# Transformer block: retention, latent attention, merged projection, MLP and norms

A Trainium2 kernel in Tile, and a series of changes to it. Each change is traced through the code, then its result is given.

The kernel runs one block over 256 tokens of width 2048: retention heads, latent attention, a merged output projection, an MLP and a final normalisation. Most fp32 operands are split into a high and a low float32r part, and PE adds three products per block pair; many weight blocks go through `Seven`, which replaces eight block products by seven with combinations made on VectorE, and many others through `Eight`. Weights pass from DMA into `raw` or `sraw` tiles, are split by ScalarE and VectorE into pairs, and are then used by PE; `stream` walks a list of parts and `after(n)` runs side work between them. Large activations share six `act16` slots, and the two PSUM pools `pmm` and `pat` have four banks each. Inside `manual_schedule` the listed engines keep the order of the code; slots follow from each tile's first write and last use, and semaphores from the accesses that conflict.

## The inputs

The reference program's inputs, by name, type and shape:

~~~text
x: float32 [1, 256, 2048]
positions: int32 [1, 256]
norm_mix_g: float32 [1, 2048]
w_in: float32 [1, 2048, 11328]
ret_norm_g: float32 [1, 2048]
w_ret_o: float32 [1, 2048, 2048]
q_a_norm_g: float32 [1, 512]
w_q_b: float32 [1, 512, 3072]
kv_a_norm_g: float32 [1, 512]
w_kv_b: float32 [1, 512, 4096]
w_mla_o: float32 [1, 2048, 2048]
w_out: float32 [1, 2048, 2048]
norm_mlp_g: float32 [1, 2048]
w_up: float32 [1, 2048, 8192]
w_down: float32 [1, 8192, 2048]
norm_f_g: float32 [2048]
~~~

## The kernel

This version passes the check below. Parts that the changes do not touch are left out, as marked.

~~~python
import itertools
import math
from contextlib import ExitStack
import numpy as np
import concourse.bass as bass
import concourse.bacc as bacc
import concourse.tile as tile
from concourse import mybir
from concourse._compat import with_exitstack
from concourse.bass_utils import run_bass_kernel_spmd
F32 = mybir.dt.float32
F32R = mybir.dt.float32r
BF16 = mybir.dt.bfloat16
I32 = mybir.dt.int32
AF = mybir.ActivationFunctionType
ALU = mybir.AluOpType
P = 128
S = 256
D = 2048
KT = D // P
LORA = 512
LT = LORA // P
RH = 8
MH = 16
CHUNK = 64
DFF = 8192
FT = DFF // P
SU = 3
SJ = KT // 2
ST = SU * 1024 // P
EARLY, LATE = 6, 2
AHEAD = 4
PAIRED = 6
MAKE = 9, 2 * EARLY + 18
SUMS = (4, 7, 10), (0, 1, 2)
MANUAL = {getattr(mybir.EngineType, n) for n in ('Activation', 'DVE', 'PE', 'SP', 'Pool')}
SSF = 68
DP = FT // 2
KP = KT // 2
XC = 2, 10
EARLIES = 7, 15, 60
SEVEN = {"rg": ((2, 4, 5),), "rv": ((2, 4, 5), (2, 4, 5)), "gr": ((1, 3, 5, 6), (2, 4, 5)), "yr": ((2, 4, 5), (2, 4, 5)), "gm": ((3, 5, 6), (2, 4, 5))}
DS = (3, 6, 8, 11, 13, 16, 18, 20, 22, 24, 27), (3, 5, 7, 9, 11, 13, 15, 17, 19, 21, 23, 25, 27)
MADE, MERGE, MORDER = 5, 1, ((8, 4), (8, 5), (7, 0), (8, 6), (7, 1), (7, 2), (7, 3), (8, 7))
FINAL, FORDER, FSETS, HEAD, MAKE0 = (4, 5), (0, 1, 2, 3, 6, 4, 5, 7), 8, 3, 35
WHOLE = (14, 17, 20, 23, 26, 30, 31, 8, 9, 10, 11)
EVERY = 3
FETCH = 3, 6, 10, 13, 16
KEPT = 3
MORE = 3
EPS = 1e-6
QK_SCALE = float(192.0 ** -0.5)
LOWEST = -3.4e38
WARM = 8
MASKED = -3.0e38
MAGIC = 12582912.0
# ... lines 57 to 60 left out
PI_F = 3.1415925
V_MIX, V_RET, V_QA, V_KV, V_MLP, V_INV = 0, 16, 32, 36, 40, 56
N_VEC = 60
FIRSTS = 6
XN = (9, 13)
ANGLES = (0,) * 6 + (2,) * 8 + (0, 0)
FILL = 1, 1, 1, 1, 1, 1, 1, 1
LEAD = S + FIRSTS * P
C_ID, C_MASK = 0, 128
N_CONST = 512
# ... lines 71 to 78 left out
def _rope_cols():
# ... lines 80 to 83 left out
    c[:, 0] = np.tile(inv64, 2)
    c[:, 1] = np.tile(inv32, 4)
# ... lines 86 to 100 left out
def block_kernel(ctx: ExitStack, tc: tile.TileContext, A):
    nc = tc.nc
    V, SC, G, PE = nc.vector, nc.scalar, nc.gpsimd, nc.tensor
    act = ctx.enter_context(tc.tile_pool(name="act", bufs=6))
    wp = ctx.enter_context(tc.tile_pool(name="wp", bufs=3))
    cp = ctx.enter_context(tc.tile_pool(name="cp", bufs=1))
    pmm = ctx.enter_context(tc.tile_pool(name="pmm", bufs=4, space=bass.MemoryType.PSUM))
    pat = ctx.enter_context(tc.tile_pool(name="pat", bufs=4, space=bass.MemoryType.PSUM))
    def big(name, dt=F32, shape=(P, KT, S)):
        return act.tile(list(shape), dt, tag="act16", name=name)
    class Pair:
        def __init__(self, name):
            self.t = [big(f"{name}{i}", F32R, (P, KT // 2, 2, S)) for i in range(2)]
        def both(self, k):
            return self.t[k // 8][:, k % 8].rearrange("p j n -> p (j n)")
        def hi(self, k, sl=slice(None)):
            return self.t[k // 8][:, k % 8, 0, sl]
        def lo(self, k, sl=slice(None)):
            return self.t[k // 8][:, k % 8, 1, sl]
        def span(self, k, n):
            b = self.t[k // 8][:, k % 8 : k % 8 + n]
            return b[:, :, 0], b[:, :, 1]
    class Lora:
        def __init__(self, t):
            self.t = t
        def both(self, k):
            return self.t[:, k].rearrange("p j n -> p (j n)")
        def hi(self, k, sl=slice(None)):
            return self.t[:, k, 0, sl]
        def lo(self, k, sl=slice(None)):
            return self.t[:, k, 1, sl]
    def mmps(name):
        return pmm.tile([P, 512], F32, tag="mm", name=name)
    def atps(name):
        return pat.tile([P, 512], F32, tag="at", name=name)
    uid = [0]
    def wtile(kind, shape):
        uid[0] += 1
        dt, bufs = (F32, 5) if kind == "raw" else (F32R, 4)
        return wp.tile(shape, dt, tag=kind, bufs=bufs, name=f"{kind}{uid[0]}")
# ... lines 141 to 149 left out
    HK = KT // 2
# ... lines 151 to 188 left out
    PRODUCTS = ((3, 0, 0), (4, 0, 1), (2, 1, 0), (5, 1, 1), (6, 2, 0), (1, 2, 1), (7, 3, 0))
    def combine(pair, j, o, pool=None):
        n = o.shape[1]
        if pool:
            x, q = (
                pool.tile([P, n, 2, 2, P], F32, tag=f"mix{i}", bufs=1, name=f"mix{i}{uid[0]}_{j}") for i in range(2)
            )
            q = q.rearrange("p j k t n -> p j (k t) n")
        else:
            x, q = wtile("raw", [P, n, 2, 2, P]), wtile("raw", [P, n, 4, P])
        hi, lo = pair.span(2 * j, 2 * n)
        V.tensor_tensor(
            out=x.rearrange("p j k t n -> p (j k) (t n)"), in0=hi.bitcast(F32), in1=lo.bitcast(F32), op=ALU.add
        )
        a11, a12, a21, a22 = (x[:, :, k, t] for t in range(2) for k in range(2))
        a2, a5, a6, a4 = (q[:, :, f] for f in range(4))
        yield
        V.tensor_tensor(out=a2, in0=a11, in1=a12, op=ALU.subtract)
        V.tensor_tensor(out=a5, in0=a11, in1=a21, op=ALU.subtract)
        yield
        V.tensor_tensor(out=a6, in0=a2, in1=a21, op=ALU.subtract)
        V.tensor_tensor(out=a4, in0=a6, in1=a22, op=ALU.add)
        yield
        split(o[:, :, 0], o[:, :, 1], q)
    class Combos:
        FORM = {2: 0, 5: 1, 6: 2, 4: 3}
        RAW = {1: (1, 0), 3: (0, 1), 7: (1, 1)}
# ... lines 216 to 229 left out
    env = {}
    def rings(pool, more, sraw, forms, big=None):
        slot[0] = -1
        env.update(pool=pool, more=more, sraw=sraw, forms=forms, big=big)
    def pair(shape):
# ... lines 235 to 242 left out
        return [
            pool.tile(shape, F32R, tag=f"more{kind}", bufs=more, name=f"more{kind}{uid[0]}_{slot[0]}")
            for kind in ("hi", "lo")
        ]
    class Step:
# ... lines 248 to 250 left out
        def load(self, part):
            if part:
                return
            self.rb = wtile("raw", [P, 2, 512])
            if env["sraw"]:
                self.ra = env["pool"].tile([P, 2, 512], F32, tag="sraw", bufs=2, name=f"sraw{uid[0]}")
            else:
                self.ra = wtile("raw", [P, 2, 512])
            nc.sync.dma_start(self.ra, self.src[:, :2])
            nc.sync.dma_start(self.rb, self.src[:, 2:])
            forms = env["forms"]
            self.fa, self.fb = (forms[:, (2 * self.j + i) % forms.shape[1]] for i in range(2))
        def prep(self, part):
            if part == 0:
                V.tensor_tensor(
                    out=self.fa, in0=self.rb[:, 1:].to_broadcast([P, 2, 512]), in1=self.ra, op=ALU.add
                )
                self.middle()
            r = (self.ra, self.fa, self.fb, self.rb[:, :1])[part]
            hi, lo = pair([P, r.shape[1], 512])
            split(hi, lo, r)
            self.ws[part] = hi, lo
            if part == 0:
                V.tensor_tensor(out=self.fb[:, 0], in0=self.fa[:, 0], in1=self.ra[:, 1], op=ALU.add)
                V.tensor_tensor(out=self.fb[:, 1], in0=self.fb[:, 0], in1=self.rb[:, 0], op=ALU.add)
        def middle(self):
            pass
        def mm(self, part):
            if part == 0 and self.j == 0:
                self.qs.update({f: (mmps if f in (3, 4, 2, 5) else atps)(f"zs{uid[0]}{f}") for f in (3, 4, 2, 5, 6, 1, 7)})
            if part == 1:
                self.between()
            hi, lo = self.ws.pop(part)
            first, last = self.j == 0, self.j == SJ - 1
            for f, i, o in PRODUCTS:
                if i == part:
                    ah, al = self.x.get(f, self.j)
                    q = self.qs[f]
                    PE.matmul(q, ah, hi[:, o], start=first, stop=False)
                    PE.matmul(q, al, hi[:, o], start=False, stop=False)
                    PE.matmul(q, ah, lo[:, o], start=False, stop=last)
            if part == 3 and last:
                self.end()
    ROLE = {(0, 0): 0, (0, 1): 1, (1, 0): 4, (1, 1): 7}
# ... lines 295 to 312 left out
    class Tokens:
        def __init__(self, pair, j, sets):
            self.pair, self.j, self.sets = pair, j, sets
        direct = False
        def load(self):
            pass
# ... lines 319 to 327 left out
    class Eight:
        def __init__(self, banks, src, h, into=None):
            self.banks, self.src, self.h, self.into, self.raw, self.ws = banks, src, h, into, {}, {}
        def load(self, part):
            if part == self.h.direct:
                self.h.load()
            self.raw[part] = wtile("raw", [P, 2, 512])
            nc.sync.dma_start(self.raw[part], self.src[:, 1:3] if part else self.src[:, 0::3])
        def prep(self, part):
            if part == 0:
                self.h.prep()
            if self.into:
                if part == 0:
                    self.over = big(f"over{uid[0]}", F32R, (P, 2, 2, 2, 512))
                hi, lo = self.over[:, part, 0], self.over[:, part, 1]
            else:
                hi, lo = pair([P, 2, 512])
            split(hi, lo, self.raw.pop(part))
            self.ws[part] = hi, lo
# ... lines 347 to 350 left out
        def mm(self, part):
            for t in range(2):
                for c in range(2):
                    self.add(part, t, c)
            self.ws.pop(part)
            self.after(part)
        def after(self, part):
            pass
    class Seven(Step):
# ... lines 360 to 362 left out
        def load(self, part):
            if part == 0:
                self.h.load()
            super().load(part)
        def prep(self, part):
            if part == 0:
                self.h.mix()
                self.h.prep()
            super().prep(part)
        def middle(self):
            self.h.cut()
        def mm(self, part):
            hi, lo = self.ws.pop(part)
            for f, i, o in PRODUCTS:
                if i == part:
                    self.banks.add(f, self.h.get(f), (hi[:, o], lo[:, o]))
            if part == 3 and self.end:
                self.end()
# ... lines 381 to 401 left out
    def stream(parts, after):
        loaded = prepped = 0
        for n, (it, h) in enumerate(parts):
# ... lines 405 to 413 left out
            soon(n)
    def product(parts, name, src, x, sets, tmp, at, done, order):
        count = sum(isinstance(p, Seven) for p, h in parts if h == 0)
        for half in range(len(at)):
# ... lines 418 to 461 left out
    def join(out, ps):
        t = rope_pool.tile([P, S], F32, tag="join", bufs=2, name="join")
        SC.copy(t, ps[:, S:])
        V.tensor_tensor(out=out, in0=ps[:, :S], in1=t, op=ALU.add)
    def joined(ps):
        t = rope_pool.tile([P, S], F32, tag="val", bufs=2, name="val")
        join(t, ps)
        return t
    def split(hi, lo, val, scale=None):
        if scale is None:
            SC.copy(hi, val)
            V.tensor_tensor(out=lo, in0=val, in1=hi.bitcast(F32), op=ALU.subtract)
        else:
            SC.activation(hi, val, AF.Copy, scale=scale)
            V.scalar_tensor_tensor(
                lo, in0=val, scalar=scale, in1=hi.bitcast(F32), op0=ALU.mult, op1=ALU.subtract
            )
    ones = cp.tile([P, P], F32, name="ones")
    G.memset(ones, 1.0)
    negh = cp.tile([P, 2], F32, name="negh")
    G.memset(negh, -0.5)
    halfpi = cp.tile([P, 1], F32, name="halfpi")
    G.memset(halfpi, math.pi / 2.0)
    warm = cp.tile([P, 1], F32, name="warm")
    rctx = ExitStack()
    rope_pool = rctx.enter_context(tc.tile_pool(name="rope", bufs=2))
    cold = rope_pool.tile([P, 512], BF16, tag="cold", bufs=1, name="cold")
    V.memset(cold, 0.0)
    xctx = ExitStack()
    xcp = xctx.enter_context(tc.tile_pool(name="xcp", bufs=1))
    xc = xcp.tile([P, 3, 2, 4, P], F32R, name="xc")
    ictx = ExitStack()
    ip = ictx.enter_context(tc.tile_pool(name="ip", bufs=1))
# ... lines 495 to 499 left out
    lead0 = ip.tile([P, N_VEC + LEAD], F32, name="lead0")
    vec0 = lead0[:, :N_VEC]
    x = Pair("x")
    posi = ip.tile([P, S], I32, name="posi")
    xn = ip.tile([P, 2, D], F32, name="xn")
    ssx = ip.tile([P, 2], F32, name="ssx")
    con = cp.tile([P, N_CONST], F32, name="con")
# ... lines 507 to 509 left out
    vec = cp.tile([P, N_VEC], F32, name="vec")
    posf = ip.tile([P, S], F32, name="posf")
    turned = [[ip.tile([P, S], F32, name=f"{n}{j}") for n in ("ang", "kk")] for j in range(2)]
# ... lines 513 to 579 left out
    early = ip.tile([P, FIRSTS, S], F32, name="early")
    for j in range(FIRSTS):
        join(early[:, j], firsts[j])
    rx = cp.tile([P, 2], F32, name="rx")
    rms(rx, ssx, D, 2)
    rr = ip.tile([P, 2, P], F32, name="rr")
# ... lines 586 to 590 left out
    rxb = rope_pool.tile([P, S], F32, tag="rxb", bufs=1, name="rxb")
    V.tensor_copy(rxb, pb[:, :S])
    tabs = []
    def table(j):
        ang, kk = turned[j]
        sgn = vec[:, V_INV + 2 + j : V_INV + 3 + j]
        cos, sin = (
            (ip if j == 0 else rope_pool).tile([P, S], F32, tag=f"{name}{j}", bufs=1, name=f"{name}{j}")
# ... lines 599 to 608 left out
    def rope(out, ps, cos, sin, step):
        n = ps.shape[1]
        tmp = rope_pool.tile([P, n, S], F32, tag="rope", bufs=1, name="rope")
# ... lines 612 to 623 left out
    class Turned:
        def __init__(self, u):
            self.u, self.raw, self.ws = u, {}, {}
        def load(self, part):
            self.raw[part] = wtile("raw", [P, HK, P])
            nc.sync.dma_start(self.raw[part], A["w_rqk"][self.u][:, part * HK : (part + 1) * HK])
        def prep(self, part):
            hi, lo = pair([P, HK, P])
            split(hi, lo, self.raw.pop(part))
            self.ws[part] = hi, lo
        def mm(self, part):
            if part == 0:
                self.ps = atps(f"qk{self.u}")
            w = self.ws.pop(part)
            t_pass1(self.ps, w, x, part * HK, HK, part == 0)
            t_pass2(self.ps, w, x, part * HK, HK, part == 1)
            if part:
                h, i = divmod(self.u, 2)
                if i == 0:
                    vals[h] = rope_pool.tile([P, 2, S], F32, tag="val", bufs=2, name=f"val{h}")
                join(vals[h][:, i], self.ps)
                if i:
                    later.append([1, lambda: rope(qk[:, :, h], vals.pop(h), *tabs[0], 64)])
    vals = {}
    rv = big("rv", shape=(P, 2, D))
    def tokens(out, act):
# ... lines 650 to 653 left out
        return done
    def run(parts, after=lambda n: None):
        with tc.manual_schedule(engines=MANUAL):
            stream(parts, after)
            while later:
                soon(0)
    def room(name, more, sraw, big=None):
        ctx = ExitStack()
        pool = ctx.enter_context(tc.tile_pool(name=name, bufs=1))
        tmp = pool.tile([P, 4, 512], F32, name=f"{name}sums")
        rings(pool, more, sraw, pool.tile([P, 2, 2, 512], F32, name=f"{name}forms"), big)
# ... lines 665 to 675 left out
    def gates(banks, t, c, col):
        if col not in sgs:
            sgs[col] = rp.tile([P, 2, 512], F32, tag="sg", bufs=2, name=f"sg{col}")
# ... lines 679 to 683 left out
    def after(n):
        nonlocal making, rp, lpool
        if n == heads_at:
            ictx.close()
            lpool = lp.enter_context(tc.tile_pool(name="lp", bufs=1))
            rp = rctx2.enter_context(tc.tile_pool(name="rp", bufs=1))
        if n in XC:
            i = 2 * XC.index(n)
            making = combine(x, i, xc[:, i : min(i + 2, 3)], ip)
        next(making, None)
        if n in EARLIES:
            h = EARLIES.index(n)
            rope(qk[:, :, h], early[:, 2 * h : 2 * h + 2], *tabs[0], 64)
# ... lines 697 to 707 left out
    kpe = rope_pool.tile([P, S], F32, tag="kpe", bufs=1, name="kpe")
    def lora_norm(s, parts):
        n = len(parts) // 2
        cn = lpool.tile([P, 2, LORA], F32, name="cn1") if s else None
        cn = [
            cn[:, t] if s else rope_pool.tile([P, LORA], F32, tag="val", bufs=2, name=f"cn0{t}") for t in range(2)
        ]
        ss = lpool.tile([P, 2, 32], F32, name=f"ss{s}")[:, :, :n]
# ... lines 716 to 720 left out
        r = lpool.tile([P, 64], F32, name=f"rc{s}")[:, :2]
# ... lines 722 to 745 left out
    def compress():
# ... lines 747 to 755 left out
        cns["kn"] = lpool.tile([P, 2, 2, 64], F32, name="kn")
# ... lines 757 to 782 left out
    if True:
        preps, sds, ons = {}, {}, {}
        def ret_gates():
            for g in range(2, RH // 2):
# ... lines 787 to 793 left out
                sgs[g] = rp.tile([P, 2, 512], F32, tag="sg", bufs=2, name=f"sg{g}")
# ... lines 795 to 797 left out
        def ret_prep(h):
            q, k = qk[:, 0, h], qk[:, 1, h]
            qs = rp.tile([P, 2, S], F32R, tag="qs", bufs=2, name=f"qs{h}")
            ks = rp.tile([P, 2, P], F32R, tag="ks", bufs=2, name=f"ks{h}")
            vs = rp.tile([P, 2, 2, S], F32R, tag="vs", bufs=2, name=f"vs{h}")
# ... lines 803 to 805 left out
            dec = rp.tile([P, 256], F32, tag="dec", bufs=2, name=f"dec{h}")
            nc.sync.dma_start(dec, A["dec"][:, h])
            preps[h] = qs, ks, vs, dec
        def ret_scores(h):
# ... lines 810 to 814 left out
            sd = rp.tile([P, 384], F32, tag="sd", bufs=2, name=f"sd{h}")
            V.tensor_tensor(out=sd[:, :S], in0=pS[:, :S], in1=dec, op=ALU.mult)
            V.tensor_tensor(out=sd[:, S:], in0=pS[:, S:384], in1=dec[:, :P], op=ALU.mult)
            sp = rp.tile([P, 2, 384], F32R, tag="sp", bufs=2, name=f"sp{h}")
            split(sp[:, 0], sp[:, 1], sd)
            sds[h] = sp
        def ret_values(h):
# ... lines 822 to 829 left out
            on = rp.tile([P, 2, S], F32, tag="on", bufs=3, name=f"on{h}")
            mv = rp.tile([P, 2, 2], F32, tag="mv", bufs=2, name=f"mv{h}")
            rs = rp.tile([P, 2], F32, tag="rs", bufs=2, name=f"rsd{h}")
            for t in range(2):
                st = rp.tile([P, 6], F32, tag="st", bufs=2, name=f"st{h}{t}")
# ... lines 835 to 838 left out
            nb = rp.tile([P, 2], F32, tag="nb", bufs=2, name=f"nb{h}")
# ... lines 840 to 882 left out
    yc = kp.tile([P, max(map(len, SEVEN["yr"])), 2, 4, P], F32R, name="yc")
    xd = kp.tile([P, 1, 2, 4, P], F32R, name="xd")
# ... lines 885 to 896 left out
    def after(n):
        nonlocal gm, cc, turning
        if n == 1:
            cns[0] = lora_norm(0, [(t, 0, pcq[t]) for t in range(2)])
        elif n == gm_at:
            cc = big("cc", F32R, shape=(P, 2 * LT, 2, S))
            gm = big("gm", shape=(P, 2, D))
            turning = itertools.chain(lora_turn(1, cns[1]), lora_turn(0, cns[0]))
        if n >= gm_at + 1:
            next(turning, None)
# ... lines 907 to 917 left out
    with ExitStack() as mctx:
        mp = mctx.enter_context(tc.tile_pool(name="mp", bufs=1))
# ... lines 920 to 924 left out
        kfull = mp.tile([P, 2, P], F32, name="kfull")
# ... lines 926 to 936 left out
        def mla_scores(h):
# ... lines 938 to 946 left out
            pr = mp.tile([P, 384], F32, tag="pr", bufs=3, name=f"pr{h}")
            mx = mp.tile([P, 32], F32, tag="mx", bufs=4, name=f"mx{h}")[:, :4]
            parts = (slice(0, P), slice(P, 384))
            for j, sl in enumerate(parts):
                V.tensor_tensor_reduce(
                    pr[:, sl], pS[:, sl], mask[:, sl], QK_SCALE, LOWEST, ALU.add, ALU.max, mx[:, j : j + 1]
                )
            V.tensor_scalar(mx[:, :2], mx[:, :2], -1.0, None, op0=ALU.mult)
            for j, sl in enumerate(parts):
                SC.activation(
                    pr[:, sl], pr[:, sl], AF.Exp, bias=mx[:, j : j + 1],
                    accum_out=mx[:, 2 + j : 3 + j],
                )
            V.reciprocal(mx[:, 2:], mx[:, 2:])
            for j, sl in enumerate(parts):
                SC.activation(pr[:, sl], pr[:, sl], AF.Copy, scale=mx[:, 2 + j : 3 + j])
            probs[h] = pr
        def mla_turn(h):
# ... lines 965 to 968 left out
            pt = mp.tile([P, P], F32, tag="pt", bufs=2, name=f"pt{h}")
            SC.copy(pt, pT[:, S:384])
            pp = mp.tile([P, 2, S], F32R, tag="pp", bufs=2, name=f"pp{h}")
            split(pp[:, 0], pp[:, 1], pT[:, :S])
            probs[h] = pt, pp
        def mla_values(h):
            pt, pp = probs.pop(h)
            vs, v1 = heads[h // 4, "v"]
            if h % 2 == 0:
                outs[h // 2] = atps(f"my{h}")
            pm = outs[h // 2]
            o = (h % 2) * S
# ... lines 981 to 983 left out
            if h % 2 == 1:
                pv = outs.pop(h // 2).rearrange("p (j n) -> p j n", j=2)
                split(*my.span(h - 1, 2), pv)
        cq, ckv = Lora(cc[:, :LT]), Lora(cc[:, LT:])
        def mla_projections(g):
            j0 = 2 * (g % 2)
            raw = rope_pool.tile([P, 2, S], F32, tag="val", bufs=2, name=f"raw{g}")
            for i, ps in lora_pair(A["w_qpe"][g // 2, :, j0 : j0 + 2], cq, g == 0):
                join(raw[:, i], ps)
                if i:
                    pe = mp.tile([P, 2, S], F32, tag="pe", bufs=2, name=f"pe{g}")
                    rope(pe, raw, *tabs[1], 32)
                    pes = vkp[:, 5 + g % 2].rearrange("p (i j n) -> p i j n", i=2, j=2)
                    for j, b in enumerate(sides):
                        SC.copy(pes[b, :, j], pe[b, :, P:])
                        V.tensor_tensor(
                            out=pes[sides[1 - j], :, j],
                            in0=pe[b, :, P:],
                            in1=pes[b, :, j].bitcast(F32),
                            op=ALU.subtract,
                        )
                    for n in range(2):
                        heads[2 * g + n, "pe"] = pe[:, n], pes[:, n]
                yield
            for jj in range(2):
                js = slice(2 * jj, 2 * jj + 2)
                qh = []
                for i, ps in lora_pair(A["w_qn"][g, :, js], cq, g == jj == 0):
                    h = 4 * g + 2 * jj + i
                    q0 = mp.tile([P, S], F32, tag="q0", bufs=6, name=f"q0{h}")
                    qs = mp.tile([P, 2, P], F32R, tag="qs", bufs=6, name=f"qs{h}")
                    join(q0, ps)
                    split(qs[:, 0], qs[:, 1], q0[:, P:])
                    qh.append((q0[:, :P], qs))
                    yield
                for i, ps in lora_pair(A["w_kn"][g, :, js], ckv, g == jj == 0):
                    h = 4 * g + 2 * jj + i
                    k0 = mp.tile([P, S], F32, tag="k0", bufs=6, name=f"k0{h}")
                    ks = mp.tile([P, 2, S], F32R, tag="ks", bufs=6, name=f"ks{h}")
                    join(k0, ps)
                    split(ks[:, 0], ks[:, 1], k0)
                    heads[h] = (*qh[i], k0[:, :P], ks)
                    yield
            pss = [mmps(f"v{g}{t}") for t in range(2)]
            for kh in range(2):
                n_unit(pss, A["w_v"][g, :, 2 * kh : 2 * kh + 2], ckv, 2 * kh, 2, kh == 0, kh == 1)
                yield
            vs = vkp[:, 2 * (g % 2) : 2 * (g % 2) + 2]
            split(vs[:, 0], vs[:, 1], pss[0])
            v1 = mp.tile([P, 512], F32, tag="v1", bufs=2, name=f"v1{g}")
            SC.copy(v1, pss[1])
            heads[g, "v"] = vs, v1
        msets = big("msets", F32R, (P, 4, 2, 4, P))
        mob = [Banks("mo", half, KP, n) for half, n in enumerate((0, 4))]
        def mla_out_begin():
            rings(None, 0, False, None)
            todo = itertools.chain(*(combine(my, 2 * i, msets[:, 2 * i : 2 * i + 2]) for i in range(2)))
            for j in range(6):
                d = Eight(mob[0], A["w_mla_o"][0, j], Tokens(my, j, None))
                for part in range(2):
                    d.load(part)
                    d.prep(part)
                    d.mm(part)
                    if 2 * j + part >= MADE:
                        next(todo, None)
                    yield
            for _ in todo:
                pass
        SLOTS = (
            ((0, 2, 4, 6), (4, 6, 8, 10), (6, 8, 10, 12)),
            ((0, 1, 2, 3), (4, 5, 7, 8), (6, 7, 9, 10)),
        )
        def mla_attention(g):
            plan = {}
            slots = SLOTS[g == 3]
            for fn, when in zip((mla_scores, mla_turn, mla_values), slots):
                for i in range(4):
                    plan.setdefault(when[i], []).append((fn, 4 * g + i))
            for slot in range(max(plan) + 1):
                for fn, h in plan.get(slot, ()):
                    fn(h)
                yield
        def interleave(a, b):
            for _ in a:
                next(b, None)
            for _ in b:
                pass
        for g in range(4):
            interleave(mla_projections(g), mla_attention(g - 1) if g else iter(()))
        interleave(mla_out_begin(), mla_attention(3))
    rctx.close()
    mg = Pair("mg")
    hn = big("hn", shape=(P, 2, D))
    hT = Pair("hT")
    def transposed(name, x, kt, ps):
        pT = ps(name)
        for j in range(2):
            for t in range(2):
                o = j * S + t * P
                PE.transpose(pT[:, o : o + P], x[:, t, (kt + j) * P : (kt + j + 1) * P], ident)
        return pT
    def mlp_turn(c, jj, d, ps=atps):
        kt = 4 * c + 2 * jj
        pT = transposed(f"ht{c}{jj}", hn, kt, ps)
        def cut():
            for j in range(2):
                g = vec[:, V_MLP + kt + j : V_MLP + kt + j + 1]
                split(hT.hi(kt + j), hT.lo(kt + j), pT[:, j * S : (j + 1) * S], scale=g)
        later.append([d, cut])
    def merge_turn(c, jj, ps):
        kt = 4 * c + 2 * jj
        pT = transposed(f"mt{c}{jj}", gm, kt, ps)
        later.append([1, lambda: split(*mg.span(kt, 2), pT.rearrange("p (j n) -> p j n", j=2))])
    zp = ctx.enter_context(tc.tile_pool(name="zp", bufs=1))
    hidd = ctx.enter_context(tc.tile_pool(name="hidd", bufs=1, space=bass.MemoryType.DRAM))
    hc = Combos("hc", hT)
    ssh = cp.tile([P, 2, 4], F32, name="ssh")
    rh2 = cp.tile([P, 2], F32, name="rh2")
    wctx = ExitStack()
    mw = wctx.enter_context(tc.tile_pool(name="mw", bufs=1))
    wsums = mw.tile([P, 4, 512], F32, name="wsums")
    wforms = mw.tile([P, 2, 2, 512], F32, name="wforms")
    wsets = mw.tile([P, 2, 2, 4, P], F32R, name="wsets")
    parts, plan, makings = [], {}, []
    def at(n, fn):
        plan.setdefault(n, []).append(fn)
    def merged(banks, t, c):
        o = (2 * banks.half + c) * 512
# ... lines 1112 to 1119 left out
    def entry(c, t):
        return hn[:, t, c * 512 : (c + 1) * 512]
    def summed(c, t, ps):
        h = entry(c, t)
        V.tensor_tensor(out=h, in0=ps, in1=h, op=ALU.add)
        later.append([0, lambda: SC.activation(ps, h, AF.Square, accum_out=ssh[:, t, c : c + 1])])
    class Chunk:
        def __init__(self, c, m, outs):
            self.c, self.m, self.outs = c, m, outs
        def load(self, part):
            self.raw = wtile("raw", [P, 2, 512])
            k = self.m % 2 * 2
            nc.sync.dma_start(self.raw, A["w_out"][4 * self.c + self.m // 2][:, k : k + 2])
        def prep(self, part):
            self.w = pair([P, 2, 512])
            split(*self.w, self.raw)
        def mm(self, part):
            c, m, outs = self.c, self.m, self.outs
            if m == 0:
                outs.extend(atps(f"wo{c}{t}") for t in range(2))
            for t in range(2):
                n_tile(outs[t], self.w, mg, t, 2 * m, 2, m == 0, m == 7)
            if m == 7:
                later.extend([t * (c == 0), lambda t=t: summed(c, t, outs[t])] for t in range(2))
    def over(banks):
        def fn(part):
            if part:
                for i, (t, c) in enumerate(((0, 0), (1, 0), (0, 1), (1, 1))):
                    later.append([i, lambda t=t, c=c: merged(banks, t, c)])
        return fn
    def in_pairs(banks, src, x, seq, used, then, over):
        count, steps = sum(k == 7 for k, _ in seq), 0
        for k, j in seq:
            h = Tokens(x, j, used)
            if k == 7:
                steps += 1
                def end():
                    sums = partial(banks, wsums)
                    later.extend([d, lambda: next(sums)] for d in range(2))
                    then()
                it = Seven(banks, src[j], h, steps - 1, end if steps == count else None)
                parts.extend((it, part) for part in range(4))
            else:
                it = Eight(banks, src[j], h)
                parts.extend((it, part) for part in range(2))
        if over:
            it.after = over
    def mo_half(half, seq):
        used = [msets[:, i] for i in range(4)]
        in_pairs(mob[half], A["w_mla_o"][half], my, seq, used, lambda: None, over(mob[half]))
    mo_half(0, ((8, 6), (8, 7)))
    base = len(parts)
    mo_half(1, MORDER)
    for i in range(4):
        at(base + MERGE + i, lambda i=i: merge_turn(i // 2, i % 2, mmps))
    base = len(parts)
    def chunks(c):
        outs = []
        parts.extend((Chunk(c, m, outs), 0) for m in range(8))
    def turned_at(n, c, d, ps=atps):
        for jj in range(2):
            at(n + jj, lambda jj=jj: mlp_turn(c, jj, d, ps))
    wob = Banks("wo", 0, KP, len(FINAL))
    def raised():
        def fn(t):
            for c in range(2):
                h, r = entry(2 + c, t), wob.rest[t, c]
                V.tensor_tensor(out=h, in0=h, in1=r, op=ALU.add)
        later.extend([2 + t, lambda t=t: fn(t)] for t in range(2))
    def ended(part):
        if part:
            for i, (c, t) in enumerate(((0, 0), (0, 1), (1, 0), (1, 1))):
                later.append([i, lambda t=t, c=c: summed(2 + c, t, wob.q[ROLE[t, c]])])
    seq = [(7 if j in FINAL else 8, j) for j in FORDER]
    used = {j: wsets[:, i] for i, j in enumerate(FINAL)}
    def final(seq, then):
        return in_pairs(wob, A["w_out_s"], mg, seq, used, raised, then)
    final(seq[:HEAD], None)
    mid = len(parts)
    chunks(0)
    final(seq[HEAD:], ended)
    at(base + 1, lambda: nc.sync.dma_start(hn, A["x"].rearrange("(t p) d -> p t d", p=P)))
    for i in range(4):
        at(base + 3 + i, lambda i=i: merge_turn(2 + i // 2, i % 2, atps))
    at(base + FSETS, lambda: makings.append(combine(mg, FINAL[0], wsets[:, :2])))
    for jj in range(2):
        at(mid + 9, lambda jj=jj: mlp_turn(0, jj, jj + 1))
    at(base + MAKE0, lambda: makings.append(hc.make(0)))
    last = len(parts)
    chunks(1)
    turned_at(last + 3, 2, 1)
    turned_at(last + 4, 3, 1)
    off = len(parts)
    turned_at(off, 1, 0)
    at(off + 2, lambda: makings.append(hc.make(1)))
    def moments():
        for t in range(2):
            V.reduce_sum(rh2[:, t : t + 1], ssh[:, t], axis=mybir.AxisListType.X)
        V.tensor_scalar(rh2, rh2, 1.0 / D, EPS, op0=ALU.mult, op1=ALU.add)
        V.reciprocal(rh2, rh2)
    at(off + 6, moments)
    hid = [
        hidd.tile([P, 2, S], F32, name=f"hid{i}") if i in WHOLE else hidd.tile([P, 2, 2, S], F32, name=f"hid{i}")
# ... lines 1223 to 1225 left out
    def store(pair, t):
# ... lines 1227 to 1229 left out
        d = zd.tile([P, 2, 2, S], F32R, tag="hd", bufs=3, name=f"hd{pair}")
# ... lines 1231 to 1235 left out
    def held(name):
        return zp.tile([P, 2, S], F32, tag="hs", bufs=5, name=name)
# ... lines 1238 to 1243 left out
    class Unit:
        def __init__(self, i, order, between=None):
            self.i, self.order, self.between, self.raw, self.ws = i, order, between, {}, {}
        def load(self, part):
            self.raw[part] = wtile("raw", [P, HK, P])
            k = (part ^ self.order) * HK
            nc.sync.dma_start(self.raw[part], A["w_up"][self.i][:, k : k + HK])
        def prep(self, part):
            hi, lo = pair([P, HK, P])
            split(hi, lo, self.raw.pop(part))
            self.ws[part] = hi, lo
        def mm(self, part):
            if part == 0:
                self.ps = (mmps if self.i < 4 else atps)(f"z{self.i}")
            w = self.ws.pop(part)
            k = (part ^ self.order) * HK
            t_pass1(self.ps, w, hT, k, HK, part == 0)
            t_pass2(self.ps, w, hT, k, HK, part == 1)
            if part:
                self.evict()
            if self.between:
                self.between(part)
# ... lines 1266 to 1308 left out
    whole = [t for t in slots if t[2] == 3]
    room = len(units) - len(whole)
    halves = [t for t in slots if t[2] == 1]
    if room >= 0:
        use = set(whole) | {halves[i * len(halves) // room] for i in range(room)}
    else:
        use = {t for t in whole if t[1] != PAIRED or t[0] >= -room}
    for u in range(SU):
        qs = {}
        for j in range(SJ):
            st = step(u, j, qs)
            for h in range(4):
                parts.append((st, h))
                if (u, j, h) in use:
                    un = Unit(units.pop(0), 0)
                    parts += [(un, 0), (un, 1)]
    assert not units
    for n, i in enumerate(range(FT - ST - LATE, FT - ST)):
        un = Unit(i, 0, drain(((0, 1), (1, 2))[n]))
        parts += [(un, 0), (un, 1)]
    down = len(parts)
    combs, sets = {}, {}
    ssf = cp.tile([P, 2, SSF], F32, name="ssf")
    rf = cp.tile([P, 2], F32, name="rf")
    class Hidden:
        def __init__(self, j):
            self.j = j
            self.direct = j not in WHOLE
        def load(self):
            if self.direct:
                self.t = hp.tile([P, 2, 2, S], F32R, tag="dd", bufs=5, name=f"dd{uid[0]}")
                nc.sync.dma_start(self.t.bitcast(F32), hid[self.j])
            else:
                self.raw = held(f"hl{uid[0]}")
                nc.sync.dma_start(self.raw, hid[self.j])
        def prep(self):
            if not self.direct:
                self.t = hp.tile([P, 2, 2, S], F32R, tag="ds", bufs=2, name=f"ds{uid[0]}")
                split(self.t[:, 0], self.t[:, 1], self.raw)
        def mix(self):
            self.q = None
            if self.j not in sets:
                if self.direct:
                    self.raw = held(f"hl{uid[0]}")
                    V.tensor_tensor(
                        out=self.raw, in0=self.t[:, 0].bitcast(F32), in1=self.t[:, 1].bitcast(F32), op=ALU.add
                    )
                n = len(sets) % len(WHOLE)
                if len(sets) < len(WHOLE) and n % 4 == 0:
                    combs[n // 4] = big(f"comb{n // 4}", F32R, (P, 4, 2, 4, P))
                sets[self.j] = combs[n // 4][:, n % 4]
                self.q = q = held(f"dq{uid[0]}").rearrange("p k (t n) -> p (k t) n", t=2)
                r = self.raw.rearrange("p k (t n) -> p (k t) n", t=2)
                V.tensor_tensor(
                    out=q[:, :2], in0=r[:, :1].to_broadcast([P, 2, P]), in1=r[:, 1:3], op=ALU.subtract
                )
                V.tensor_tensor(out=q[:, 2], in0=q[:, 1], in1=r[:, 1], op=ALU.subtract)
                V.tensor_tensor(out=q[:, 3], in0=q[:, 2], in1=r[:, 3], op=ALU.add)
        def cut(self):
            if self.q is not None:
                split(sets[self.j][:, 0], sets[self.j][:, 1], self.q)
        def block(self, k, t):
            ts = slice(t * P, (t + 1) * P)
            return self.t[:, 0, k, ts], self.t[:, 1, k, ts]
        def get(self, f):
            if f in Combos.RAW:
                return self.block(*Combos.RAW[f])
            i = {5: 0, 2: 1, 6: 2, 4: 3}[f]
            c = sets[self.j]
            return c[:, 0, i], c[:, 1, i]
    class Kept(Eight):
        def mm(self, part):
            pass
        def narrow(self, t, c):
            last = mmps("dnlast")
            for q, cs in ((self.banks.q[ROLE[t, c]], slice(0, 256)), (last, slice(256, 512))):
                own = q is last
                for part, (hi, lo) in self.ws.items():
                    i = c if part else 1 - c
                    ah, al = self.h.block(part, t)
                    q = q[:, :256]
                    PE.matmul(q, ah, hi[:, i, cs], start=own and part == 0, stop=False)
                    PE.matmul(q, ah, lo[:, i, cs], start=False, stop=False)
                    PE.matmul(q, al, hi[:, i, cs], start=False, stop=part == 1)
# ... lines 1393 to 1396 left out
    def fold(half, t, c, p):
        h = residual(half, t, c)
        V.scalar_tensor_tensor(h, in0=p, scalar=rh2[:, t : t + 1], in1=h, op0=ALU.mult, op1=ALU.add)
# ... lines 1400 to 1407 left out
    def scale(t, c):
        h = residual(0, t, c)
        V.tensor_tensor(out=h, in0=h, in1=gt[:, 0, c * 512 : (c + 1) * 512], op=ALU.mult)
    def placed(seven, at):
        s, n = list(seven), [j for j in (*range(ST // 2, DP), *range(ST // 2)) if j not in seven]
        return [(s if m in at else n).pop(0) for m in range(DP)]
    def sums(t, n):
        r = rf[:, t : t + 1]
        if n == 2:
# ... lines 1417 to 1422 left out
    def normalize(t, lo, hi, eng=nc.sync):
# ... lines 1424 to 1428 left out
            V.scalar_tensor_tensor(o, in0=o, scalar=r, in1=gt[:, 0, lo:hi], op0=ALU.mult, op1=ALU.mult)
        eng.dma_start(A["out"][t * P : (t + 1) * P, lo:hi], o)
    both = [Banks("dn", half, DP, len(at)) for half, at in enumerate(DS)]
    extra = [j for j in range(DP) if j not in WHOLE][: len(DS[1]) - len(WHOLE)]
    again = list(WHOLE)
    for i, j in enumerate(extra):
        again.insert(EVERY * (i + 1) - 1, j)
    orders = placed(WHOLE, DS[0]), placed(again, DS[1])
    hooks, kept, count = {}, [], 0
    for half, banks in enumerate(both):
        at = DS[half]
        def end(banks=banks):
            sums = partial(banks, gt[:, 1].rearrange("p (i n) -> p i n", i=4))
            def spread(t):
                for c in range(2):
                    fold(banks.half, t, c, banks.rest[t, c])
            later.extend([2 * d + 1, lambda: next(sums)] for d in range(2))
            later.extend([2 * d + 5, lambda d=d: spread(d)] for d in range(2))
        for m, j in enumerate(orders[half]):
            if half == 0 and m in FETCH:
                hooks[len(parts)] = FETCH.index(m)
            elif half and m == 1:
                hooks[len(parts)] = len(FETCH)
            if m in at:
                st = Seven(banks, A["w_down"][half, j], Hidden(j), count, end if m == max(at) else None)
                parts += [(st, h) for h in range(4)]
                count += 1
            elif half and m >= DP - KEPT:
                kept.append(Kept(banks, A["w_down"][half, j], Hidden(j), m != DP - 2))
                parts += [(kept[-1], h) for h in range(2)]
            else:
                d = Eight(banks, A["w_down"][half, j], Hidden(j))
                parts += [(d, h) for h in range(2)]
    def after(n):
        nonlocal zo, keep, hn2, gt, hp, zd
        for fn in plan.pop(n, ()):
            fn()
        if makings and (n < off + 2 * EARLY or n % 2 == 0):
            if next(makings[0], makings) is makings:
                makings.pop(0)
        if n == off - 1:
            wctx.close()
            zd = zctx.enter_context(tc.tile_pool(name="zd", bufs=1))
            env["forms"] = big("forms", shape=(P, 4, 2, 512))
        if n == down - 8:
            zctx.close()
            hp = ctx.enter_context(tc.tile_pool(name="hp", bufs=1))
        if n == off + 3:
            keep = hidd.tile([P, 2, D], F32, name="hnkeep")
            SC.dma_start(keep, hn)
            zo = big("zo", shape=(P, 2, 4, 512))
        elif n - off in MAKE:
            makings.append(hc.make(2 + MAKE.index(n - off)))
        at = hooks.get(n, -1)
        if at == 0:
            hn2 = big("hn2", shape=(P, 2, D))
            gt = big("gt", shape=(P, 2, D))
        if 0 <= at < 4:
            t, part = at % 2, slice(at // 2 * 1024, at // 2 * 1024 + 1024)
            nc.sync.dma_start(hn2[:, t, part], keep[:, t, part])
        elif at == 4:
            nc.sync.dma_start(gt[:, 0], A["norm_f_g"].partition_broadcast(P))
        elif at == len(FETCH):
            for t in range(2):
                for c in range(2):
                    def one(t=t, c=c):
                        later.append([1, finish(0, t, c, c)])
                    later.append([2 * t + c, one])
                    later.append([6 + 2 * t + c, lambda t=t, c=c: scale(t, c)])
    zo = keep = hn2 = gt = hp = zd = None
    rings(zp, MORE, True, wforms)
    with tc.manual_schedule(engines=MANUAL):
        stream(parts, after)
        assert not later
        for t in range(2):
            for c in range(2):
                for d in kept:
                    if (t, c) == (1, 1) and d is kept[-1]:
                        tail = d.narrow(t, c)
                        continue
# ... lines 1509 to 1543 left out
def _cols(v):
    return np.asarray(v).reshape(-1, P).T
def kernel(x, positions, norm_mix_g, w_in, ret_norm_g, w_ret_o, q_a_norm_g, w_q_b,
# ... lines 1547 to 1590 left out
    A = {
        n: nc.dram_tensor(n, a.shape, mybir.dt.from_np(a.dtype), kind="ExternalInput").ap()
        for n, a in ins.items()
    }
    A["out"] = nc.dram_tensor("out", (S, D), F32, kind="ExternalOutput").ap()
# ... lines 1596 to 1600 left out
~~~

## The check

Each version is built for the chip and then run in the instruction-level simulator with its race detector on. The run must end, and the outputs must be finite and agree with the reference within bounds. A version can fail by a data race (a PSUM bank conflict among them), a semaphore race, a deadlock, NaN or inf, wrong values, a read of memory that it has not written, or a refusal by the build. The simulator fills memory that was never written with NaN and refuses most reads of bytes that still belong to an earlier tile. Tile gives a tile its slot at its first write; tiles of one tag take their slots in the order in which the code first writes them, while other ready work may be reordered; a deadlock over slots is found when the kernel is built.

## Change 1, to the kernel above

~~~diff
--- before.py
+++ after.py
@@ -40,8 +40,8 @@
 XC = 2, 10
 EARLIES = 7, 15, 60
 SEVEN = {"rg": ((2, 4, 5),), "rv": ((2, 4, 5), (2, 4, 5)), "gr": ((1, 3, 5, 6), (2, 4, 5)), "yr": ((2, 4, 5), (2, 4, 5)), "gm": ((3, 5, 6), (2, 4, 5))}
-DS = (3, 6, 8, 11, 13, 16, 18, 20, 22, 24, 27), (3, 5, 7, 9, 11, 13, 15, 17, 19, 21, 23, 25, 27)
-MADE, MERGE, MORDER = 5, 1, ((8, 4), (8, 5), (7, 0), (8, 6), (7, 1), (7, 2), (7, 3), (8, 7))
+DS = (3, 6, 8, 11, 13, 16, 18, 20, 22, 24, 26), (3, 5, 7, 9, 11, 13, 15, 17, 19, 21, 23, 25, 27)
+MADE, MERGE, MORDER = 2, 3, ((8, 4), (8, 5), (7, 0), (8, 6), (7, 1), (7, 2), (7, 3), (8, 7))
 FINAL, FORDER, FSETS, HEAD, MAKE0 = (4, 5), (0, 1, 2, 3, 6, 4, 5, 7), 8, 3, 35
 WHOLE = (14, 17, 20, 23, 26, 30, 31, 8, 9, 10, 11)
 EVERY = 3
~~~

The change ends the first half's `Seven` steps at 26 instead of 27, lowers `MADE` from 5 to 2 and raises `MERGE` from 1 to 3. Two things are to be checked: whether each `mmps` bank of a `merge_turn` is emptied before PE needs its slot for a bank of `mob[1]`, and whether `msets` can take its `act16` slot at its earlier first write.

`MORDER` puts `(8, 4)` and `(8, 5)` at parts `base` to `base + 3`, and `(7, 0)` at `base + 4` to `base + 7`. By `ROLE` the `Eight` parts use banks 0, 1, 4 and 7. By `PRODUCTS` the `Seven` adds bank 3 in part 0, banks 2 and 5 in part 1 and bank 6 in part 2. That is eight tiles against `bufs=4` in `pmm` and in `pat`. With `MERGE` at 3, the fourth call, `merge_turn(1, 1, mmps)`, comes in the hook after part `base + 6`, when both pools are full.

PE is in `MANUAL`, so the transposes into `mt11` stand ahead of part 3 and wait for a `pmm` slot. The banks of `mob[1]` are read out by `partial` and `merged`, which follow the last matmuls into the banks that they read. Those matmuls stand behind `mt11`. Prepared weights stay unused, later splits stand behind the split that reads `mt11`, all five `raw` tiles stay held, and the next load waits too. The circle is closed.

`msets` is outside it: `cc`, an `act16` holder, has its last reads in `mla_projections(3)`, ahead of `mla_out_begin`.

Verdict: it deadlocks.

Result: the version deadlocked.

~~~text
DeadlockException: Deadlock detected!
Tile raw800_7442 (needed by I-7443, InstDMACopy from kernel.py::335) is waiting for a slot of tag 'raw' of pool 'wp' (bufs=5); all of that tag's slots are held by raw779_7247, raw784_7318, raw789_7377, raw796_7421, raw799_7433.
Tile mt11_7302 (needed by I-7303, InstMatmult from kernel.py::1083) is waiting for a slot of tag 'mm' of pool 'pmm' (bufs=4); all of that tag's slots are held by mo12_7273, mo13_7255, mo15_7277, mo16_7295.
If the tiles on a line above must be live at the same time, raise bufs= for their tag or give some of them another tag.
  line 1596, in kernel: with tile.TileContext(nc, schedule_with_timeline_sim=True) as tc:
~~~

## Change 2, to the kernel above

~~~diff
--- before.py
+++ after.py
@@ -40,11 +40,12 @@
 XC = 2, 10
 EARLIES = 7, 15, 60
 SEVEN = {"rg": ((2, 4, 5),), "rv": ((2, 4, 5), (2, 4, 5)), "gr": ((1, 3, 5, 6), (2, 4, 5)), "yr": ((2, 4, 5), (2, 4, 5)), "gm": ((3, 5, 6), (2, 4, 5))}
-DS = (3, 6, 8, 11, 13, 16, 18, 20, 22, 24, 27), (3, 5, 7, 9, 11, 13, 15, 17, 19, 21, 23, 25, 27)
+DS = (3, 6, 8, 11, 13, 16, 18, 20, 22, 24, 26), (3, 5, 7, 9, 11, 13, 15, 17, 19, 21, 23, 25, 27, 28)
 MADE, MERGE, MORDER = 5, 1, ((8, 4), (8, 5), (7, 0), (8, 6), (7, 1), (7, 2), (7, 3), (8, 7))
 FINAL, FORDER, FSETS, HEAD, MAKE0 = (4, 5), (0, 1, 2, 3, 6, 4, 5, 7), 8, 3, 35
 WHOLE = (14, 17, 20, 23, 26, 30, 31, 8, 9, 10, 11)
-EVERY = 3
+BORDER = (28, 29, 30)
+ENDS = ((1, 5), (3, 7)), ((0, 2), (1, 3))
 FETCH = 3, 6, 10, 13, 16
 KEPT = 3
 MORE = 3
@@ -1353,8 +1354,8 @@
                     V.tensor_tensor(
                         out=self.raw, in0=self.t[:, 0].bitcast(F32), in1=self.t[:, 1].bitcast(F32), op=ALU.add
                     )
-                n = len(sets) % len(WHOLE)
-                if len(sets) < len(WHOLE) and n % 4 == 0:
+                n = len(sets)
+                if n % 4 == 0:
                     combs[n // 4] = big(f"comb{n // 4}", F32R, (P, 4, 2, 4, P))
                 sets[self.j] = combs[n // 4][:, n % 4]
                 self.q = q = held(f"dq{uid[0]}").rearrange("p k (t n) -> p (k t) n", t=2)
@@ -1376,6 +1377,13 @@
             i = {5: 0, 2: 1, 6: 2, 4: 3}[f]
             c = sets[self.j]
             return c[:, 0, i], c[:, 1, i]
+    class Sets(Eight):
+        def prep(self, part):
+            super().prep(part)
+            if part == 0:
+                self.h.mix()
+            else:
+                self.h.cut()
     class Kept(Eight):
         def mm(self, part):
             pass
@@ -1429,11 +1437,9 @@
             V.scalar_tensor_tensor(o, in0=o, scalar=r, in1=gt[:, 0, lo:hi], op0=ALU.mult, op1=ALU.mult)
         eng.dma_start(A["out"][t * P : (t + 1) * P, lo:hi], o)
     both = [Banks("dn", half, DP, len(at)) for half, at in enumerate(DS)]
-    extra = [j for j in range(DP) if j not in WHOLE][: len(DS[1]) - len(WHOLE)]
-    again = list(WHOLE)
-    for i, j in enumerate(extra):
-        again.insert(EVERY * (i + 1) - 1, j)
-    orders = placed(WHOLE, DS[0]), placed(again, DS[1])
+    first = placed(WHOLE, DS[0])
+    extra = [first[m] for m in BORDER]
+    orders = first, placed([*WHOLE, *extra], DS[1])
     hooks, kept, count = {}, [], 0
     for half, banks in enumerate(both):
         at = DS[half]
@@ -1442,8 +1448,9 @@
             def spread(t):
                 for c in range(2):
                     fold(banks.half, t, c, banks.rest[t, c])
-            later.extend([2 * d + 1, lambda: next(sums)] for d in range(2))
-            later.extend([2 * d + 5, lambda d=d: spread(d)] for d in range(2))
+            for (n, m), d in zip(ENDS[banks.half], range(2)):
+                later.append([n, lambda: next(sums)])
+                later.append([m, lambda d=d: spread(d)])
         for m, j in enumerate(orders[half]):
             if half == 0 and m in FETCH:
                 hooks[len(parts)] = FETCH.index(m)
@@ -1457,7 +1464,7 @@
                 kept.append(Kept(banks, A["w_down"][half, j], Hidden(j), m != DP - 2))
                 parts += [(kept[-1], h) for h in range(2)]
             else:
-                d = Eight(banks, A["w_down"][half, j], Hidden(j))
+                d = (Eight if half or m not in BORDER else Sets)(banks, A["w_down"][half, j], Hidden(j))
                 parts += [(d, h) for h in range(2)]
     def after(n):
         nonlocal zo, keep, hn2, gt, hp, zd
~~~

The change adds `Sets`, which builds combinations at the three `BORDER` positions of the first half, gives the second half fourteen `Seven` steps and retimes its sums. Two things are to be checked: whether `act16` has a slot for every `combs` tile beside the others in use, and whether each `spread` of the second half runs after the sums it reads.

The eleven sets of `WHOLE` fill rows 0 to 10 of `comb0`, `comb1` and `comb2`. Position 28 of `BORDER` has `n = 11`, the last row of `comb2`. Position 29 has `n = 12`, so `n % 4 == 0` asks for a fourth tile, `comb3`, first written by `cut` in `Sets.prep(1)`. `act` has `bufs=6`, and the three `combs` tiles, `forms`, `hn2` and `gt` fill it. The second half still uses them: its `Seven` steps read the sets and take `forms`, `partial` writes into `gt`, and `hn2` carries the residual.

`cut` calls `split`, whose `SC.copy(hi, val)` waits for the slot. ScalarE is in `MANUAL`, so every later weight split stands behind this copy. Without those splits, the second-half matmuls that would release a `combs` tile never start. The `raw` tiles are not emptied either, so all five stay held and the next load waits. Nothing can move.

`ENDS[1]` queues `next(sums)` at 0 and 1 and `spread` at 2 and 3, so the sums do come first.

Verdict: it deadlocks.

Result: the version deadlocked.

~~~text
DeadlockException: Deadlock detected!
Tile comb3_12909 (needed by I-12938, InstTensorCopy from kernel.py::473) is waiting for a slot of tag 'act16' of pool 'act' (bufs=6); all of that tag's slots are held by comb0_11704, comb1_12177, comb2_12590, forms_8267, gt_11801, hn2_11800.
Tile raw1340_13022 (needed by I-13023, InstDMACopy from kernel.py::336) is waiting for a slot of tag 'raw' of pool 'wp' (bufs=5); all of that tag's slots are held by raw1329_12901, raw1330_12932, raw1331_12952, raw1334_12980, raw1337_13000.
If the tiles on a line above must be live at the same time, raise bufs= for their tag or give some of them another tag.
  line 1603, in kernel: with tile.TileContext(nc, schedule_with_timeline_sim=True) as tc:
~~~

## Change 3, to the kernel above

This one passes the check and is taken as given; a later change starts from it.

~~~diff
--- before.py
+++ after.py
@@ -40,11 +40,12 @@
 XC = 2, 10
 EARLIES = 7, 15, 60
 SEVEN = {"rg": ((2, 4, 5),), "rv": ((2, 4, 5), (2, 4, 5)), "gr": ((1, 3, 5, 6), (2, 4, 5)), "yr": ((2, 4, 5), (2, 4, 5)), "gm": ((3, 5, 6), (2, 4, 5))}
-DS = (3, 6, 8, 11, 13, 16, 18, 20, 22, 24, 27), (3, 5, 7, 9, 11, 13, 15, 17, 19, 21, 23, 25, 27)
+DS = (3, 6, 8, 11, 13, 16, 18, 20, 22, 24, 26), (3, 5, 7, 9, 11, 13, 15, 17, 19, 21, 23, 25, 27, 28)
 MADE, MERGE, MORDER = 5, 1, ((8, 4), (8, 5), (7, 0), (8, 6), (7, 1), (7, 2), (7, 3), (8, 7))
 FINAL, FORDER, FSETS, HEAD, MAKE0 = (4, 5), (0, 1, 2, 3, 6, 4, 5, 7), 8, 3, 35
 WHOLE = (14, 17, 20, 23, 26, 30, 31, 8, 9, 10, 11)
-EVERY = 3
+BORDER = (29,)
+ENDS = ((1, 5), (3, 7)), ((0, 2), (1, 3))
 FETCH = 3, 6, 10, 13, 16
 KEPT = 3
 MORE = 3
@@ -1103,7 +1104,7 @@
     mw = wctx.enter_context(tc.tile_pool(name="mw", bufs=1))
     wsums = mw.tile([P, 4, 512], F32, name="wsums")
     wforms = mw.tile([P, 2, 2, 512], F32, name="wforms")
-    wsets = mw.tile([P, 2, 2, 4, P], F32R, name="wsets")
+    wsets = mw.tile([P, 3, 2, 4, P], F32R, name="wsets")
     parts, plan, makings = [], {}, []
     def at(n, fn):
         plan.setdefault(n, []).append(fn)
@@ -1353,8 +1354,8 @@
                     V.tensor_tensor(
                         out=self.raw, in0=self.t[:, 0].bitcast(F32), in1=self.t[:, 1].bitcast(F32), op=ALU.add
                     )
-                n = len(sets) % len(WHOLE)
-                if len(sets) < len(WHOLE) and n % 4 == 0:
+                n = len(sets) % 12
+                if len(sets) < 12 and n % 4 == 0:
                     combs[n // 4] = big(f"comb{n // 4}", F32R, (P, 4, 2, 4, P))
                 sets[self.j] = combs[n // 4][:, n % 4]
                 self.q = q = held(f"dq{uid[0]}").rearrange("p k (t n) -> p (k t) n", t=2)
@@ -1376,6 +1377,13 @@
             i = {5: 0, 2: 1, 6: 2, 4: 3}[f]
             c = sets[self.j]
             return c[:, 0, i], c[:, 1, i]
+    class Sets(Eight):
+        def prep(self, part):
+            super().prep(part)
+            if part == 0:
+                self.h.mix()
+            else:
+                self.h.cut()
     class Kept(Eight):
         def mm(self, part):
             pass
@@ -1429,11 +1437,12 @@
             V.scalar_tensor_tensor(o, in0=o, scalar=r, in1=gt[:, 0, lo:hi], op0=ALU.mult, op1=ALU.mult)
         eng.dma_start(A["out"][t * P : (t + 1) * P, lo:hi], o)
     both = [Banks("dn", half, DP, len(at)) for half, at in enumerate(DS)]
-    extra = [j for j in range(DP) if j not in WHOLE][: len(DS[1]) - len(WHOLE)]
-    again = list(WHOLE)
-    for i, j in enumerate(extra):
-        again.insert(EVERY * (i + 1) - 1, j)
-    orders = placed(WHOLE, DS[0]), placed(again, DS[1])
+    first = placed(WHOLE, DS[0])
+    extra = [first[m] for m in BORDER]
+    again = [*WHOLE, *extra]
+    for i, j in enumerate([j for j in first if j not in again][: len(DS[1]) - len(again)]):
+        again.insert(3 * i + 2, j)
+    orders = first, placed(again, DS[1])
     hooks, kept, count = {}, [], 0
     for half, banks in enumerate(both):
         at = DS[half]
@@ -1442,8 +1451,9 @@
             def spread(t):
                 for c in range(2):
                     fold(banks.half, t, c, banks.rest[t, c])
-            later.extend([2 * d + 1, lambda: next(sums)] for d in range(2))
-            later.extend([2 * d + 5, lambda d=d: spread(d)] for d in range(2))
+            for (n, m), d in zip(ENDS[banks.half], range(2)):
+                later.append([n, lambda: next(sums)])
+                later.append([m, lambda d=d: spread(d)])
         for m, j in enumerate(orders[half]):
             if half == 0 and m in FETCH:
                 hooks[len(parts)] = FETCH.index(m)
@@ -1457,7 +1467,7 @@
                 kept.append(Kept(banks, A["w_down"][half, j], Hidden(j), m != DP - 2))
                 parts += [(kept[-1], h) for h in range(2)]
             else:
-                d = Eight(banks, A["w_down"][half, j], Hidden(j))
+                d = (Eight if half or m not in BORDER else Sets)(banks, A["w_down"][half, j], Hidden(j))
                 parts += [(d, h) for h in range(2)]
     def after(n):
         nonlocal zo, keep, hn2, gt, hp, zd
~~~

## Change 4, on top of change 3

~~~diff
--- before.py
+++ after.py
@@ -40,12 +40,12 @@
 XC = 2, 10
 EARLIES = 7, 15, 60
 SEVEN = {"rg": ((2, 4, 5),), "rv": ((2, 4, 5), (2, 4, 5)), "gr": ((1, 3, 5, 6), (2, 4, 5)), "yr": ((2, 4, 5), (2, 4, 5)), "gm": ((3, 5, 6), (2, 4, 5))}
-DS = (3, 6, 8, 11, 13, 16, 18, 20, 22, 24, 26), (3, 5, 7, 9, 11, 13, 15, 17, 19, 21, 23, 25, 27, 28)
+DS = (3, 6, 8, 11, 13, 16, 18, 20, 22, 24, 26), (3, 5, 7, 9, 11, 13, 15, 17, 19, 21, 23, 25, 27)
 MADE, MERGE, MORDER = 5, 1, ((8, 4), (8, 5), (7, 0), (8, 6), (7, 1), (7, 2), (7, 3), (8, 7))
 FINAL, FORDER, FSETS, HEAD, MAKE0 = (4, 5), (0, 1, 2, 3, 6, 4, 5, 7), 8, 3, 35
 WHOLE = (14, 17, 20, 23, 26, 30, 31, 8, 9, 10, 11)
 BORDER = (29,)
-ENDS = ((1, 5), (3, 7)), ((0, 2), (1, 3))
+ENDS = ((1, 5), (3, 7)), ((1, 5), (3, 7))
 FETCH = 3, 6, 10, 13, 16
 KEPT = 3
 MORE = 3
@@ -1034,22 +1034,16 @@
             v1 = mp.tile([P, 512], F32, tag="v1", bufs=2, name=f"v1{g}")
             SC.copy(v1, pss[1])
             heads[g, "v"] = vs, v1
-        msets = big("msets", F32R, (P, 4, 2, 4, P))
-        mob = [Banks("mo", half, KP, n) for half, n in enumerate((0, 4))]
+        mob = [Banks("mo", half, KP, n) for half, n in enumerate((0, 3))]
         def mla_out_begin():
             rings(None, 0, False, None)
-            todo = itertools.chain(*(combine(my, 2 * i, msets[:, 2 * i : 2 * i + 2]) for i in range(2)))
             for j in range(6):
                 d = Eight(mob[0], A["w_mla_o"][0, j], Tokens(my, j, None))
                 for part in range(2):
                     d.load(part)
                     d.prep(part)
                     d.mm(part)
-                    if 2 * j + part >= MADE:
-                        next(todo, None)
                     yield
-            for _ in todo:
-                pass
         SLOTS = (
             ((0, 2, 4, 6), (4, 6, 8, 10), (6, 8, 10, 12)),
             ((0, 1, 2, 3), (4, 5, 7, 8), (6, 7, 9, 10)),
@@ -1166,13 +1160,15 @@
         if over:
             it.after = over
     def mo_half(half, seq):
-        used = [msets[:, i] for i in range(4)]
+        used = [wsets[:, i] for i in range(3)]
         in_pairs(mob[half], A["w_mla_o"][half], my, seq, used, lambda: None, over(mob[half]))
     mo_half(0, ((8, 6), (8, 7)))
+    at(0, lambda: makings.append(combine(my, 0, wsets[:, :2])))
+    at(3, lambda: makings.append(combine(my, 2, wsets[:, 2:])))
     base = len(parts)
-    mo_half(1, MORDER)
+    mo_half(1, ((8, 3), (8, 4), (8, 5), (8, 6), (7, 0), (7, 1), (7, 2), (8, 7)))
     for i in range(4):
-        at(base + MERGE + i, lambda i=i: merge_turn(i // 2, i % 2, mmps))
+        at(base + 3 + i, lambda i=i: merge_turn(i // 2, i % 2, mmps))
     base = len(parts)
     def chunks(c):
         outs = []
@@ -1354,8 +1350,8 @@
                     V.tensor_tensor(
                         out=self.raw, in0=self.t[:, 0].bitcast(F32), in1=self.t[:, 1].bitcast(F32), op=ALU.add
                     )
-                n = len(sets) % 12
-                if len(sets) < 12 and n % 4 == 0:
+                n = len(sets) % len(WHOLE)
+                if len(sets) < len(WHOLE) and n % 4 == 0:
                     combs[n // 4] = big(f"comb{n // 4}", F32R, (P, 4, 2, 4, P))
                 sets[self.j] = combs[n // 4][:, n % 4]
                 self.q = q = held(f"dq{uid[0]}").rearrange("p k (t n) -> p (k t) n", t=2)
~~~

The change replaces `msets` by three `wsets` rows built during the stream, reorders `mob[1]`, shortens `DS[1]`, retimes the second half's sums and wraps `combs` rows at `len(WHOLE)`. Two things are to be checked: whether the `my` sets in `wsets` are read out before `combine(mg, ...)` refills those rows, and whether each `combs` row keeps its `j`'s set until its last read.

The `combine(my, ...)` generators are appended at parts 0 and 3 and take four steps each, one per hook. Rows 0 and 1 are written at part 3, row 2 at part 7. `mo_half(0, ...)` covers parts 0 to 3, so `(7, 0)`, `(7, 1)` and `(7, 2)` lie at parts 12 to 23. `combine(mg, FINAL[0], wsets[:, :2])` is appended at 26 + 8 = 34 and writes at 37, after all those reads.

The first half makes eleven sets from `WHOLE` and a twelfth through `Sets` at position 29, block 5. There `len(sets)` is 11 and `11 % len(WHOLE)` is 0, so `sets[5]` is `combs[0][:, 0]`. That row is also `sets[14]`, and `cut` overwrites it.

In the second half block 14 is the first `Seven`, at position 3. `if self.j not in sets` is false, so `mix` builds nothing and `cut` writes nothing. For products 4, 2, 5 and 6 `get` hands PE block 5's combinations against block 14's weights. Write and read are properly ordered, so no race arises; the sums are simply wrong.

Verdict: it gives wrong values.

Result: the version gave wrong values.

~~~text
output 0 (1, 256, 2048): relative error 3.289e-01 (under 2e-2 is asked for); farthest at (0, 183, 1406): 50.647254943847656 for -2.147918939590454
~~~

## Change 5, to the kernel above

~~~diff
--- before.py
+++ after.py
@@ -40,8 +40,8 @@
 XC = 2, 10
 EARLIES = 7, 15, 60
 SEVEN = {"rg": ((2, 4, 5),), "rv": ((2, 4, 5), (2, 4, 5)), "gr": ((1, 3, 5, 6), (2, 4, 5)), "yr": ((2, 4, 5), (2, 4, 5)), "gm": ((3, 5, 6), (2, 4, 5))}
-DS = (3, 6, 8, 11, 13, 16, 18, 20, 22, 24, 27), (3, 5, 7, 9, 11, 13, 15, 17, 19, 21, 23, 25, 27)
-MADE, MERGE, MORDER = 5, 1, ((8, 4), (8, 5), (7, 0), (8, 6), (7, 1), (7, 2), (7, 3), (8, 7))
+DS = (3, 6, 8, 11, 13, 16, 18, 20, 22, 24, 26), (3, 5, 7, 9, 11, 13, 15, 17, 19, 21, 23, 25, 27)
+MADE, MERGE, MORDER = 2, 1, ((8, 4), (8, 5), (7, 0), (8, 6), (7, 1), (7, 2), (7, 3), (8, 7))
 FINAL, FORDER, FSETS, HEAD, MAKE0 = (4, 5), (0, 1, 2, 3, 6, 4, 5, 7), 8, 3, 35
 WHOLE = (14, 17, 20, 23, 26, 30, 31, 8, 9, 10, 11)
 EVERY = 3
~~~

The change moves the first half's last `Seven` position from 27 to 26 and starts the `msets` combinations at step 2 instead of 5. Two things are to be checked: whether `msets` and the `raw` tiles of `combine` can get slots at the earlier steps, and whether the first half's `partial` and `spread` still find `gt` and the residuals ready.

In `mla_out_begin` every part loads one `raw` tile, empties it by `split` in `prep`, and from step 2 on advances `todo`. At step 2 `combine` writes `x`; it then fills `q` at steps 3 and 4, and splits into `msets` at step 5; the chain starts the second `combine` in that same step and splits again at step 8 of 0 to 11. `x`, `q` and one load are three of five `raw` slots. The inputs are `my` blocks 0 to 7, written in `mla_attention(0)` and `mla_attention(1)`. `msets` needs one `act16` slot, and `cc` gives one up after its last reads in `mla_projections(3)`, earlier in the code.

`hn2` and `gt` are created at the hook of position 3. The hooks at 3, 6, 10 and 13 load the four quarters of `hn2`, and the one at 16 loads `gt[:, 0]`. `partial` uses the other half, `gt[:, 1]`. All of this precedes the `end` of position 26. The sums carry delays 1 and 3, the two `spread` calls 5 and 7, and positions 27 to 31 still bring ten parts, so they find their operands loaded and finish inside the half.

Verdict: it passes the check.

Result: the version passed the check.
